# A change to a kernel

A Trainium2 kernel in raw Bass. Each change is traced through the code before it is run; then its result is given, and at the end why.

## The inputs

From the reference program:

~~~python
D_MODEL = 1024
BATCH = 1
SEQ = 256
DEPTH = 2
DEC_BATCH = 8
DEC_SEQ = 1
PAST_LEN = 1024
PAGE_SIZE = 128
N_A_LAYERS = DEPTH // 2
N_B_LAYERS = DEPTH - N_A_LAYERS
A_HEADS = 4
A_INNER = 2 * D_MODEL
A_HEAD_DIM = A_INNER // A_HEADS
A_CONV_W = 4
A_CHUNK = 64
B_HEADS = 16
B_KV_HEADS = 4
B_GROUP = B_HEADS // B_KV_HEADS
B_HEAD_DIM = D_MODEL // B_HEADS
WINDOW = 128
N_BUCKETS = 32
MAX_DISTANCE = 128
P_HEADS = 8
N_KEYS = 128
N_EXPERTS = N_KEYS * N_KEYS
D_KEY = 256
P_TOPK = 16
P_BLOCK = 128
DN_ALPHA = (2 * DEPTH) ** 0.25
DN_BETA = (8 * DEPTH) ** -0.25
LN_EPS = 1e-5
NEG_INF = -1e30
kernel_name = 'yoco_mlstm_swa_sink_peer_step'
~~~

The reference program's inputs, by name, type and shape:

~~~text
x_prompt: float32 [1, 256, 1024]
x_sample: float32 [8, 1, 1024]
state_mlstm_C: float32 [1, 8, 4, 512, 512]
state_mlstm_n: float32 [1, 8, 4, 512]
state_mlstm_m: float32 [1, 8, 4]
state_mlstm_conv: float32 [1, 8, 3, 2048]
cache_k_win: float32 [8, 128, 4, 64]
cache_v_win: float32 [8, 128, 4, 64]
a_w_in: float32 [1, 1024, 4104]
a_b_in: float32 [1, 4104]
a_conv_w: float32 [1, 4, 2048]
a_conv_b: float32 [1, 2048]
a_w_q: float32 [1, 4, 512, 512]
a_w_k: float32 [1, 4, 512, 512]
a_w_v: float32 [1, 4, 512, 512]
a_w_out: float32 [1, 2048, 1024]
kv_w: float32 [1024, 512]
b_w_q: float32 [1, 1024, 1024]
b_w_o: float32 [1, 1024, 1024]
b_sinks: float32 [1, 16]
rel_bias: float32 [32, 16]
ln_mix_g: float32 [2, 1024]
ln_mix_b: float32 [2, 1024]
ln_ffn_g: float32 [2, 1024]
ln_ffn_b: float32 [2, 1024]
peer_w_q: float32 [2, 1024, 2048]
peer_subkeys: float32 [2, 8, 2, 128, 128]
peer_u: float32 [2, 16384, 1024]
peer_v: float32 [2, 16384, 1024]
~~~

## The kernel

This version passes the check below. Parts that the changes do not touch are left out, as marked.

~~~python
from contextlib import ExitStack
import numpy as np
import concourse.bass as bass
from concourse import mybir
F32 = mybir.dt.float32
U32 = mybir.dt.uint32
ALU = mybir.AluOpType
ACT = mybir.ActivationFunctionType
AX = mybir.AxisListType
P = 128
D = 1024
TP = 256
NSM = 8
T = TP + NSM
DC = D // P
INNER = 2048
IC = INNER // P
HA = 4
DH = INNER // HA
HC = DH // P
# ... lines 21 to 23 left out
HB = 16
HD = 64
WINDOW = 128
NB = 32
PH = 8
NK = 128
TOPK = 16
DEPTH = 2
ALPHA = (2 * DEPTH) ** 0.25
# ... lines 33 to 35 left out
RING = 4
XPW = 3 + TP + 4 * NSM
BIASW = 3 * WINDOW
U_IN = 0
U_QKV = U_IN + 2 * IC
U_OUT = U_QKV + 6 * HA
U_PQ = [U_OUT + 2 * DC, 0]
U_U = [U_PQ[0] + 2 * PH, 0]
U_V = [U_U[0] + NK, 0]
U_KV = U_V[0] + NK
U_BQ = U_KV + 4
U_BO = U_BQ + DC
U_PQ[1] = U_BO + DC
U_U[1] = U_PQ[1] + 2 * PH
U_V[1] = U_U[1] + NK
N_UNITS = U_V[1] + NK
PHASES = [("pool", U_IN, U_QKV), ("pe", U_QKV, U_PQ[0]), ("pool", U_PQ[0], U_V[0]), ("dve", U_V[0], U_KV),
          ("pe", U_KV, U_BQ), ("pool", U_BQ, U_BO), ("pe", U_BO, U_PQ[1]), ("pool", U_PQ[1], U_V[1]),
          ("dve", U_V[1], N_UNITS)]
def _before(n, *kinds):
    return sum(max(0, min(n, b) - a) for kind, a, b in PHASES if kind in kinds)
def n_split(n):
    return _before(n, "pool", "dve")
COLS = {}
_at = 0
for _n, _c in (("mix_g", 2 * DC), ("mix_b", 2 * DC), ("ffn_g", 2 * DC), ("ffn_b", 2 * DC), ("eps", 1)):
# ... lines 62 to 66 left out
for _n, _c in (("b_in", 2 * IC), ("conv_w", CONV_W * IC), ("conv_b", IC), ("causal", P), ("fold", NSM)):
# ... lines 68 to 71 left out
_at = 0
for _n, _c in (("ident", P), ("iota", P), ("ones", P)):
    CONSTS[_n] = (_at, _c)
# ... lines 75 to 83 stand in the diff
def build(nc, io):
    with ExitStack() as ctx:
        _build(nc, io, ctx)
def _build(nc, io, ctx):
    def sb(name, shape, dt=F32):
        return ctx.enter_context(nc.sbuf_tensor(name, shape, dt))
    sems = {}
    def sem(name):
        if name not in sems:
            sems[name] = ctx.enter_context(nc.semaphore(name))
        return sems[name]
    f32r = mybir.dt.float32r
    n_big, n_x = NK * T, DC * T
    sizes = [("big", n_big), ("raw", RING * 1024), ("halves", 4096), ("xh", n_x), ("xl", n_x), ("scb", 4096),
             ("top", 528 + 2 * 256 + 2 * 128 + 384 + 768), ("const", NCONST), ("cols", NCOLS)]
# ... lines 99 to 110 left out
    big = area("big")
# ... lines 112 to 115 left out
    xh = rounded("xh", "xh", [P, DC, T])
    xl = rounded("xl", "xl", [P, DC, T])
    wsplit = rounded("wsplit", "scb", [P, 4, 2, T])
    xh_f, xl_f, split_f, wsplit_f = (v[:].bitcast(F32) for v in (xh, xl, split, wsplit))
# ... lines 120 to 122 left out
    def col(name, i):
        return cols[:, COLS[name][0] + i:COLS[name][0] + i + 1]
    ident, iota, ones = cst("ident"), cst("iota"), cst("ones")
# ... lines 126 to 141 left out
    top = area("top")
    carve = carver(top)
    tmp = carve(528)
# ... lines 145 to 156 left out
    pa = ctx.enter_context(nc.psum_tensor("pa", [P, 4, 512], F32))
    pb = ctx.enter_context(nc.psum_tensor("pb", [P, 4, 512], F32))
    carve = carver(big)
    so = carve(IC, T)
# ... lines 161 to 189 left out
    xc = big[:, n_big - IC * T:].rearrange("p (c t) -> p c t", t=T)
# ... lines 191 to 195 left out
    carve = carver(top)
# ... lines 197 to 205 left out
    carve = carver(big)
# ... lines 207 to 212 left out
    bias = carve(HB, 2 * WINDOW)
# ... lines 214 to 216 left out
    ot = carve(DC, T)
# ... lines 218 to 220 left out
    mx = carve(2, 4)
    sx = carve(2, 4)
    dx = carve(2, 4)
# ... lines 224 to 232 stand in the diff
    scores = scb.rearrange("p (a h n) -> p a h n", a=2, n=NK)
    score_of = [scores[:, 0], scores[:, 1], pb[:, :, :].rearrange("p b (h n) -> p (b h) n", n=NK)]
    hot = scb.rearrange("p (s k t n) -> p s k t n", s=2, k=2, t=8)
    landed = [sem(f"unit_landed_{k}") for k in range(RING)]
    units_used = sem("units_used")
    halves_used = sem("halves_used")
    high_done = sem("high_done")
    low_done = {k: sem(f"low_done_{k}") for k in ("pool", "dve")}
# ... lines 241 to 253 stand in the diff
        sp.dma_start(x, io["x"]).then_inc(sem("x_in"), 16)
        for k in range(RING):
            sp.dma_start(ring[:, k, :], io["units"][k]).then_inc(landed[k], 16)
# ... lines 257 to 264 left out
        for kind, a, b in PHASES:
            done = _before(a, kind)
            b = min(b, N_UNITS - RING)
            with sp.Fori(0, (b - a) // RING) as it:
                for k in range(RING):
                    if kind == "pe":
                        sp.wait_ge(units_used, it * RING + (done + k + 1))
                    else:
                        sp.wait_ge(low_done[kind], it * (2 * RING) + 2 * (done + k + 1))
                    sp.dma_start(ring[:, k, :], io["units"][it * RING + (a + RING + k)]).then_inc(landed[k], 16)
    @block.tensor
    def _(pe):
        unit = [0]
        group = [0]
        def mm(out, lhs, rhs, start=True, stop=True):
            return pe.matmul(out, lhs, rhs, start=start, stop=stop)
        def next_unit():
            n = unit[0]
            pe.wait_ge(landed[n % RING], 16 * (n // RING + 1))
            unit[0] += 1
            return ring[:, n % RING, :]
        def next_bank():
            g = group[0]
            if g >= 4:
                pe.wait_ge(evacuated, g - 3)
            group[0] += 1
            return pa[:, g % 4, :]
        def project(src, n_tiles):
            for _ in range(n_tiles):
                w = next_unit()
                out = next_bank()
                for k in range(DC):
                    last = mm(out[:, 0:T], w[:, k * P:(k + 1) * P], src[:, k, :], k == 0, k == DC - 1)
                last.then_inc(units_used, 1)
        def three(out, w_set, w_at, high, low, first, last):
            w = slice(w_at, w_at + P)
# ... lines 301 to 330 stand in the diff
                if a:
                    pe.wait_ge(sem("scores_copied"), 2 * L + a)
                for h in range(2 * PH):
                    last = mm(pb[0:n, h // 4, (h % 4) * NK:(h % 4 + 1) * NK], pq[:, h, t0:t0 + n], skeys[:, h, :])
                last.then_inc(sem("scores_done"), 1)
            base, g0 = unit[0], group[0]
            low0 = 2 * _before(base, "pool")
            assert base % RING == 0 and base == U_U[L]
            def u_unit(it, i):
                pe.wait_ge(evacuated, it * RING + (g0 + i - 3))
                x_tile(pa[:, (g0 + i) % 4, 0:T], "pool", it * (2 * RING) + (low0 + 2 * i + 2), n_split(base) + i)
            with pe.Fori(0, TURN_AT // RING) as it:
# ... lines 343 to 345 left out
            for a, (t0, n) in enumerate(TILES):
                for b, src in enumerate((sel_i, sel_j)):
                    pe.transpose(pb[:, b, t0:t0 + n], src[0:n, a, :], ident[0:n, 0:n])
# ... lines 349 to 351 left out
            for i in range(TURN_AT, SPREAD_AT):
# ... lines 353 to 374 left out
            unit[0] += NK
            group[0] += NK
            pe.wait_ge(sem("gates_applied"), n0 + SETS)
            pe.wait_ge(evacuated, group[0])
            base = unit[0]
            low0 = 2 * _before(base, "dve")
            def y_unit(low_count, w_count, k, first=False, last=False):
                pe.wait_ge(sem("w_low"), w_count)
                for half in range(2):
                    pe.wait_ge(low_done["dve"], low_count - 1 + half)
                    for c in range(4):
                        out = (pa, pb)[half][:, c, 0:T]
                        ins = three(out, 2 * (k % 2) + half, c * P, wsplit[:, k, 0, :], wsplit[:, k, 1, :], first, last)
# ... lines 388 to 396 left out
            unit[0] += NK
# ... lines 398 to 401 left out
            for k in range(DC):
                last = mm(pb[0:HA, g, 0:T], w_gate[:, k, g * HA:(g + 1) * HA], x[:, k, :], k == 0, k == DC - 1)
# ... lines 404 to 411 stand in the diff
            pe.transpose(pb[:, 2, 8 + s * HA:8 + (s + 1) * HA], rows[0:HA, 7, s * P:(s + 1) * P], ident[0:HA, 0:HA])
        pe.transpose(pb[:, 2, 16:20], em_row[0:HA].rearrange("p a b -> p (a b)"), ident[0:HA, 0:HA])
# ... lines 414 to 416 left out
        def head_project(h):
            if h >= 2:
                pe.wait_ge(sem("head_done"), h - 1)
            if h == 0:
                pe.wait_ge(sem("conv_done"), IC)
            for part in range(2):
                for _ in range(2):
                    w = next_unit()
                    for m in range(2):
                        out = next_bank()
# ... lines 427 to 429 left out
                    last.then_inc(units_used, 1)
            if h == 0:
                pe.wait_ge(sem("gate_cols_kept"), 1)
            for u in range(2):
                w = next_unit()
                for k in range(2):
                    kk = 2 * u + k
                    src = xp[:, h * HC + kk, :]
                    rhs = w[:, k * DH:(k + 1) * DH]
                    mm(pb[:, 0, :], src[:, 3:3 + P], rhs, kk == 0, kk == HC - 1)
                    mm(pb[:, 1, :], src[:, 3 + P:3 + TP], rhs, kk == 0, kk == HC - 1)
                    last = mm(pb[0:NSM, 2, :], src[:, TP + 6:XPW:4], rhs, kk == 0, kk == HC - 1)
                last.then_inc(units_used, 1)
        def head_prompt(h):
# ... lines 444 to 459 left out
            mm(pb[:, 3, P:TP], ones[:, 0:P], p1, False, True).then_inc(sem("den_done"), 1)
# ... lines 461 to 506 left out
        for h in range(HA):
            if h:
                pe.wait_ge(sem("head_gated"), h)
            if h + 1 < HA:
                head_project(h + 1)
# ... lines 512 to 529 stand in the diff
            for k in range(4):
                kk = 4 * u + k
                rhs = w[:, k * 256:(k + 1) * 256]
                mm(pb[:, 0, 0:256], x[:, kk, 0:P], rhs, kk == 0, kk == DC - 1)
# ... lines 534 to 540 stand in the diff
        def att_scores(i):
            blk, g4 = groups[i]
            if i >= 2:
                pe.wait_ge(sem("att_scored"), i - 1)
            for e in range(4):
                half, c = e // 2, 2 * g4 + e % 2
                r = slice(half * HD, (half + 1) * HD)
                nk = P * (blk + 1)
                last = mm(pa[:, 2 * (i % 2) + e // 2, (e % 2) * 256:(e % 2) * 256 + nk],
                          qb[r, c, blk * P:(blk + 1) * P], ktb[r, c // 4, 0:nk])
            last.then_inc(sem("att_scores"), 1)
        def att_values(i):
# ... lines 553 to 564 left out
            for e in range(4):
                half, c = e // 2, 2 * g4 + e % 2
                g = 2 * (c // 4) + half
                for s in range(blk + 1):
                    last = mm(pb[half * HD:(half + 1) * HD, 2, (e % 2) * P:(e % 2 + 1) * P],
# ... lines 570 to 587 left out
        for b in range(NSM):
            for G in range(2):
                o = 256 + (b * 2 + G) * 8
# ... lines 591 to 597 stand in the diff
    @block.scalar
    def _(act):
        group = [0]
        chain = [0]
        def link(ins):
            chain[0] += 1
            ins.then_inc(sem("act_chain"), 1)
            act.wait_ge(sem("act_chain"), chain[0])
        def bank(units):
            kind = [k for k, a, b in PHASES if a < units <= b][0]
            if kind == "pe":
                act.wait_ge(units_used, _before(units, "pe"))
            else:
                act.wait_ge(halves_used, 2 * n_split(units))
            group[0] += 1
            return pa[:, (group[0] - 1) % 4, 0:T]
        def high(slot, n, count, landed_count, used_count=None):
            act.wait_ge(landed[slot], landed_count)
            for half in range(2):
                if used_count is not None:
                    act.wait_ge(halves_used, used_count + half)
                nc.scalar.copy(split[:, 2 * (n % 2) + half, 0, :], ring[:, slot, half * 512:(half + 1) * 512]).then_inc(
                    high_done, 1)
        def high_at(u):
            n = n_split(u)
            high(u % RING, n, 0, 16 * (u // RING + 1), 2 * n - 3 if n >= 2 else None)
        def high_loop(it, u):
# ... lines 625 to 638 stand in the diff
                src = bank(U_PQ[L] + h + 1)
                high_at(U_PQ[L] + h + 2)
                nc.scalar.copy(pq[:, h, :], src).then_inc(evacuated, 1)
            for a, (t0, n) in enumerate(TILES[0:2]):
                act.wait_ge(sem("scores_done"), 3 * L + a + 1)
                nc.scalar.copy(score_of[a].rearrange("p h n -> p (h n)"),
                               pb[:, :, :].rearrange("p b n -> p (b n)")).then_inc(sem("scores_copied"), 1)
            g0 = group[0]
# ... lines 647 to 661 stand in the diff
                last = nc.scalar.activation(v, v, ACT.Exp)
            last.then_inc(sem("best_exp"), 1)
            for i in range(EXP_AT, SPREAD_AT):
                u_row(0, i)
            act.wait_ge(sem("choice_kept"), L + 1)
            for k in range(RING):
                u_row(0, SPREAD_AT + k)
            with act.Fori(1, (NK - SPREAD_AT) // RING) as it:
                for k in range(RING):
                    u_row(it, SPREAD_AT + k)
            group[0] += NK
            act.wait_ge(sem("row_gated"), n_r + NK - SPREAD_AT)
            act.wait_ge(sem("gates_applied"), SETS * (L + 1))
            n0 = n_split(U_V[L])
            def w_high(it, i):
                if it is not None:
                    act.wait_ge(halves_used, it * (2 * RING) + 2 * (n0 + i - 3))
                nc.scalar.copy(wsplit[:, i % 4, 0, :], big[:, bass.ds(it * (4 * T) + i * T, T)] if it is not None
                               else w3[:, i, :]).then_inc(sem("w_high"), 1)
# ... lines 681 to 687 left out
                    high_loop(it, U_V[L] + k + 2)
                    w_high(it, k + 2)
            for k in range(2):
# ... lines 691 to 697 stand in the diff
        act.wait_ge(sem("gate_pre"), 1)
        nc.scalar.activation(rows[0:HA, 0, 0:T], pb[0:HA, 0, 0:T], ACT.Identity, bias=b_rows[0:HA, 0:1]).then_inc(
            sem("gate_i"), 1)
        link(nc.scalar.activation(rows[0:HA, 1, 0:T], pb[0:HA, 1, 0:T], ACT.Identity, bias=b_rows[0:HA, 1:2]))
        link(nc.scalar.activation(rows[0:HA, 2, 0:T], rows[0:HA, 1, 0:T], ACT.Abs))
        link(nc.scalar.activation(rows[0:HA, 2, 0:T], rows[0:HA, 2, 0:T], ACT.Exp, scale=-1.0))
        nc.scalar.activation(rows[0:HA, 2, 0:T], rows[0:HA, 2, 0:T], ACT.Ln, bias=1.0).then_inc(sem("gate_soft"), 1)
        act.wait_ge(sem("gate_scanned"), 1)
        nc.scalar.activation(rows[0:HA, 6, 0:T], rows[0:HA, 6, 0:T], ACT.Exp, scale=-1.0)
        nc.scalar.activation(em_row[0:HA], em_row[0:HA], ACT.Exp, scale=-1.0)
        nc.scalar.activation(rows[0:HA, 7, :], rows[0:HA, 7, :], ACT.Exp).then_inc(sem("gate_exps"), 1)
        act.wait_ge(sem("cols_in"), 32)
        def silu(c):
            act.wait_ge(sem("conv_summed"), c + 1)
            acc = conv_acc[:, c % 2, :]
            nc.scalar.activation(xc[:, c, 0:TP], acc[:, 0:TP], ACT.Silu, bias=col_a("conv_b", c))
            nc.scalar.activation(xc[:, c, TP:T], acc[:, TP + 3:XPW - 3:4], ACT.Silu,
                                 bias=col_a("conv_b", c)).then_inc(sem("conv_done"), 1)
        for c in range(IC):
            src = bank(U_IN + c + 1)
            high_at(U_IN + c + 2)
            b = col_a("b_in", c)
            nc.scalar.activation(xp[:, c, 3:3 + TP], src[:, 0:TP], ACT.Identity, bias=b)
            nc.scalar.activation(xp[:, c, TP + 6:XPW:4], src[:, TP:T], ACT.Identity, bias=b).then_inc(evacuated, 1)
            if c:
                silu(c - 1)
        silu(IC - 1)
        for c in range(IC):
            src = bank(U_IN + IC + c + 1)
            if c < IC - 2:
                high_at(U_IN + IC + c + 2)
            nc.scalar.activation(so[:, c, :], src, ACT.Sigmoid, bias=col_a("b_in", IC + c)).then_inc(evacuated, 1)
        def head_keep(h):
# ... lines 731 to 734 left out
            for i, (dst, scale) in enumerate(((qt, 1.0), (kt, DH ** -0.5))):
                for m in range(HC):
                    src = bank(n + 2 * i + m // 2 + 1)
                    nc.scalar.mul(dst[:, h % 2, m, :], src, scale).then_inc(evacuated, 1)
            act.wait_ge(units_used, _before(n + 6, "pe"))
            for s in range(2):
                nc.scalar.copy(vn[:, h % 2, s, :], pb[:, s, :])
            nc.scalar.copy(vs[0:NSM, h % 2, :], pb[0:NSM, 2, :]).then_inc(sem("v_kept"), 1)
        head_keep(0)
        for h in range(HA):
# ... lines 745 to 755 left out
            for c in range(HC):
                act.wait_ge(sem("c_done"), HC * h + c + 1)
                nc.scalar.copy(c_out[:, c, :], pb[:, 2 + c % 2, :]).then_inc(sem("c_kept"), 1)
            act.wait_ge(sem("n_done"), h + 1)
            nc.scalar.copy(n_prompt[:, h, :], pb[:, 0, 0:HC]).then_inc(sem("n_kept"), 1)
            for b in range(NSM):
                n = NSM * h + b
                act.wait_ge(sem(f"state_in_{n % 3}"), 16 * (n // 3 + 1))
                v = cs[:, n % 3].rearrange("p c e -> p (c e)")
# ... lines 765 to 773 stand in the diff
        x_high(1)
        peer(0)
        norm(1)
        x_high(2)
        for c in range(2):
            src = bank(U_KV + c + 1)
            nc.scalar.copy(ktb[:, c, :], src).then_inc(evacuated, 1)
        act.wait_ge(units_used, _before(U_KV + 4, "pe"))
        for s in range(2):
            nc.scalar.copy(vnb[:, s, :], pb[:, s, 0:256])
        nc.scalar.copy(vsb[0:NSM, :], pb[0:NSM, 2, 0:256]).then_inc(sem("vb_kept"), 1)
        high_at(U_BQ)
        high_at(U_BQ + 1)
        for c in range(DC):
            src = bank(U_BQ + c + 1)
            if c < DC - 2:
                high_at(U_BQ + c + 2)
            nc.scalar.copy(qb[:, c, :], src).then_inc(evacuated, 1)
        for i in range(8):
# ... lines 793 to 798 left out
            src = pb[:, 0:2, :].rearrange("p b (e s q) -> p (b e) s q", e=2, s=2)
            nc.scalar.copy(pt[:, i % 2, :, 0:nb, :], src[:, :, 0:nb, :]).then_inc(sem("att_turned_kept"), 1)
# ... lines 801 to 816 stand in the diff
    def _(dve):
        V = nc.vector
        chain = [0]
        def link(ins):
# ... lines 821 to 854 stand in the diff
                dve.wait_ge(high_done, count + half)
                V.tensor_tensor(split[:, 2 * (n % 2) + half, 1, :], ring[:, slot, o],
                                split_f[:, 2 * (n % 2) + half, 0, :], ALU.subtract).then_inc(low_done["dve"], 1)
# ... lines 858 to 869 left out
        def choose(L, a, n):
            if a < 2:
                dve.wait_ge(sem("scores_copied"), 2 * L + a + 1)
            else:
                dve.wait_ge(sem("scores_done"), 3 * L + 3)
            sc = score_of[a][0:n]
            top16([sc[:, h] for h in range(2 * PH)], [top_s[0:n, h] for h in range(2 * PH)],
                  [top_iu[0:n, h] for h in range(2 * PH)], n)
            ts = top_s[0:n].rearrange("p (h two) k -> p h two k", two=2)
            cand = sc.rearrange("p (h two) (b c) -> p h (two b) c", two=2, c=TOPK)
            for h in range(PH):
                last = V.tensor_tensor(cand[:, h], ts[:, h, 0, :].rearrange("p (k o) -> p k o", o=1).to_broadcast(
                    [n, TOPK, TOPK]), ts[:, h, 1:2, :].to_broadcast([n, TOPK, TOPK]), ALU.add)
# ... lines 883 to 886 left out
            top16([flat[:, h] for h in range(PH)], [bs[:, h] for h in range(PH)],
                  [best_u[0:n, h] for h in range(PH)], n)
            i16 = iota[0:n, 0:TOPK].rearrange("p (o k) -> p o k", o=1).to_broadcast([n, TOPK, TOPK])
            tf = top_if[0:n].rearrange("p (h two) k -> p h two k", two=2)
            eq = tmp[0:n, 0:512].rearrange("p (h k r) -> p h k r", h=2, r=TOPK)
            for half, (dst, op, arg) in enumerate(((sel_i, ALU.logical_shift_right, 4), (sel_j, ALU.bitwise_and, 15))):
                link(V.tensor_scalar(rank_u[0:n], best_u[0:n], arg, None, op))
                link(V.tensor_copy(rank_f[0:n], rank_u[0:n]))
                for hq in range(PH // 2):
                    for e in range(2):
                        last = V.tensor_tensor(eq[:, e], rank_f[0:n, 2 * hq + e, :].rearrange(
                            "p (k o) -> p k o", o=1).to_broadcast([n, TOPK, TOPK]), i16, ALU.is_equal)
                    link(last)
                    for e in range(2):
                        last = V.tensor_tensor(eq[:, e], eq[:, e], tf[:, 2 * hq + e, half:half + 1, :].to_broadcast(
                            [n, TOPK, TOPK]), ALU.mult)
                    link(last)
                    link(V.tensor_reduce(dst[0:n, a, 32 * hq:32 * (hq + 1)],
                                         tmp[0:n, 0:512].rearrange("p (k r) -> p k r", r=TOPK), AX.X, ALU.add))
            V.tensor_copy(gsum[0:n, a, :], bs[:, :, 0])
            link(V.engine_nop())
# ... lines 908 to 917 stand in the diff
            link(last)
            for a, (t0, n) in enumerate(TILES):
                last = V.reciprocal(gsum[0:n, a, :], gsum[0:n, a, :])
            link(last)
            for a, (t0, n) in enumerate(TILES):
                last = V.tensor_tensor(best_s[0:n, a], best_s[0:n, a], gsum[0:n, a, :].rearrange(
                    "p (h o) -> p h o", o=1).to_broadcast([n, PH, TOPK]), ALU.mult)
# ... lines 925 to 928 left out
            def one_hots(it, s):
                for t in range(8):
                    c = it * 16 + (8 * s + t)
                    i_col, j_col, g_col = (turned[:, r, bass.ds(c, 1)] for r in range(3))
                    V.tensor_scalar(hot[:, s % 2, 1, t, :], iota, j_col, None, ALU.is_equal)
                    last = V.tensor_scalar(hot[:, s % 2, 0, t, :], iota, i_col, g_col, ALU.is_equal, ALU.mult)
                last.then_inc(sem("hot"), 1)
            def apply(it, s):
                dve.wait_ge(sem("gates_spread"), it * 2 + (n0 + s + 1))
                w = w3[:, :, bass.ds(it * 16 + 8 * s, 8)]
                g = gate_bank(s % 2).rearrange("p b (t i) -> p i (b t)", t=4)
                V.tensor_tensor(w, w, g, ALU.mult).then_inc(sem("gates_applied"), 1)
            def take_row(it, i, sets):
                dve.wait_ge(evacuated, it * RING + (peer_groups[L] - NK + i + 1))
                dve.wait_ge(sem("gates_applied"), sets)
                w = big[:, bass.ds(it * (4 * T) + i * T, T)]
# ... lines 945 to 950 stand in the diff
                dve.wait_ge(evacuated, peer_groups[L] - NK + SPREAD_AT + 2 * s)
                if s:
# ... lines 953 to 956 left out
                for k in range(2):
                    take_row(0, SPREAD_AT + 2 * s + k, n0 + s + 1)
            with dve.Fori(1, SETS // 2) as it:
                for s in range(2):
# ... lines 961 to 964 left out
                    for k in range(2):
                        take_row(it, SPREAD_AT + 2 * s + k, it * 2 + (n0 + s + 1))
            dve.wait_ge(sem("row_gated"), n_r + SPREAD_TO - SPREAD_AT)
# ... lines 968 to 970 left out
            nv = n_split(U_V[L])
# ... lines 972 to 974 left out
            def w_low(it, i):
                dve.wait_ge(sem("w_high"), it * RING + (n_w + i + 1))
                V.tensor_tensor(wsplit[:, i % 4, 1, :], big[:, bass.ds(it * (4 * T) + i * T, T)],
                                wsplit_f[:, i % 4, 0, :], ALU.subtract).then_inc(sem("w_low"), 1)
# ... lines 979 to 984 left out
                    w_low(it, k + 2)
            for k in range(2):
# ... lines 987 to 995 stand in the diff
        V.tensor_copy(rt[0:HB, WINDOW:2 * WINDOW], pb[0:HB, 2, 0:WINDOW]).then_inc(sem("bias_rows_kept"), 1)
        V.memset(qm, 0.0)
# ... lines 998 to 1004 left out
        link(V.scalar_tensor_tensor(r(1), r(1), 0.0, r(2), ALU.min, ALU.subtract))
        link(V.memset(r(5), 1.0))
        link(V.tensor_tensor_scan(r(3, 0, TP), r(5, 0, TP), r(1, 0, TP), 0.0, ALU.mult, ALU.add))
        link(V.tensor_tensor(r(4, 0, TP), r(0, 0, TP), r(3, 0, TP), ALU.subtract))
        link(V.tensor_tensor_scan(r(2, 0, TP), r(5, 0, TP), r(4, 0, TP), 0.0, ALU.mult, ALU.max))
        V.tensor_scalar(r(5, 0, TP), r(2, 0, TP), -1.0, None, ALU.mult)
        V.tensor_tensor(r(6, 0, TP), r(3, 0, TP), r(2, 0, TP), ALU.add)
        V.tensor_scalar(r(7, 0, TP), r(4, 0, TP), r(2, TP - 1, TP), None, ALU.subtract)
        link(V.tensor_tensor(r(3, TP, T), r(1, TP, T), m_in[0:HA, :], ALU.add))
        link(V.tensor_tensor(r(6, TP, T), r(3, TP, T), r(0, TP, T), ALU.max))
        V.tensor_tensor(r(7, TP, T), r(0, TP, T), r(6, TP, T), ALU.subtract)
        V.tensor_copy(em_row[0:HA, :, 0:NSM], R[:, 6:7, TP:T].to_broadcast([HA, 4, NSM]))
        V.tensor_copy(m_out[0:HA, 0:1], r(6, TP - 1, TP))
        V.tensor_copy(m_out[0:HA, 1:1 + NSM], r(6, TP, T)).then_inc(sem("m_kept"), 1)
        V.tensor_tensor(r(7, T, T + NSM), r(3, TP, T), r(6, TP, T), ALU.subtract).then_inc(sem("gate_scanned"), 1)
        dve.wait_ge(sem("cols_in"), 32)
        N = XPW - 3
        for c in range(IC):
            acc = conv_acc[:, c % 2, :]
            dve.wait_ge(evacuated, c + 1)
            if c >= 2:
                dve.wait_ge(sem("conv_done"), c - 1)
            link(V.tensor_scalar(acc, xp[:, c, 3:3 + N], col_a("conv_w", 3 * IC + c), None, ALU.mult))
# ... lines 1028 to 1042 left out
        for h in range(HA):
# ... lines 1044 to 1047 left out
            V.tensor_scalar(p1, pb[:, 3, P:TP], gcol[:, HA + h:HA + h + 1], 0.0, ALU.add, ALU.min).then_inc(
# ... lines 1049 to 1056 left out
            V.tensor_tensor(p1, p1, pb[:, 2, TP:TP + P], ALU.mult).then_inc(sem("weights_t"), 1)
# ... lines 1058 to 1061 left out
            link(V.tensor_tensor(hn, pb[:, 0:2, :].rearrange("p b (c t) -> p (b c) t", t=TP),
                                 den.rearrange("p (o t) -> p o t", o=1).to_broadcast([P, HC, TP]), ALU.mult))
            sov = so[:, h * HC:(h + 1) * HC, 0:TP]
            V.tensor_tensor(sov, sov, hn, ALU.mult).then_inc(sem("num_used"), 1)
# ... lines 1066 to 1069 left out
            ws = sg[:, h, 0:NSM].rearrange("p (o b) -> p o b", o=1).to_broadcast([P, HC, NSM])
            wd = sg[:, h, NSM:2 * NSM].rearrange("p (o b) -> p o b", o=1).to_broadcast([P, HC, NSM])
            V.tensor_tensor(kws, k[:, :, TP:T], ws, ALU.mult)
            for c in range(HC):
                V.tensor_copy(qm[:, c].rearrange("p a b -> p (a b)")[:, 0:NSM * 33 - 32:33], q[:, c, TP:T])
            link(V.tensor_tensor(n_new[:, h], n_in[:, h], wd, ALU.mult))
            link(V.tensor_tensor(n_new[:, h], n_new[:, h], kws, ALU.add))
            for a in range(4):
                last = V.tensor_tensor(qn[:, :, a, 0:NSM], q[:, :, TP:T], n_new[:, h], ALU.mult)
            last.then_inc(sem("sample_ready"), 1)
            for b in range(NSM):
# ... lines 1081 to 1083 left out
                for c in range(HC):
                    st = cs[:, n % 3, c, :]
                    last = V.scalar_tensor_tensor(st, pb[:, 2 + b % 2, :], kws[:, c, b:b + 1], st,
                                                  ALU.mult, ALU.add)
# ... lines 1088 to 1092 left out
            V.tensor_scalar(hs, pb[:, 1, :], den_s[:, 1:2], None, ALU.mult).then_inc(
                sem("h_sample"), 1)
            dve.wait_ge(sem("head_done"), h + 1)
# ... lines 1096 to 1106 stand in the diff
        dve.wait_ge(evacuated, bq_groups)
        link(V.engine_nop())
        pitch = big.ap[0][0]
        for half in range(2):
            rr = slice(half * HD, (half + 1) * HD)
            base = qbd[rr, 0, 0, 2 * half:2 * half + 1]
            for G in range(2):
                dst = bass.AP(base.tensor, base.offset + G * (P + 8),
# ... lines 1115 to 1118 left out
        for i in range(8):
# ... lines 1120 to 1125 left out
            src = pa[:, 2 * (i % 2):2 * (i % 2) + 2, :].rearrange("p b (e k) -> p (b e) k", e=2)[:, :, 0:nk]
            link(V.scalar_tensor_tensor(s4, src, HD ** -0.5, bias[:, 4 * g4:4 * g4 + 4, 2 * P - nk:2 * P],
                                        ALU.mult, ALU.add))
# ... lines 1129 to 1132 left out
            V.tensor_tensor(dn, sk, m, ALU.subtract)
            V.tensor_tensor(s4, s4, m.rearrange("p (e o) -> p e o", o=1).to_broadcast([P, 4, nk]),
                            ALU.subtract).then_inc(sem("att_shifted"), 1)
            dve.wait_ge(sem("att_exp"), i + 1)
            link(V.tensor_reduce(sx[:, i % 2, :], s4, AX.X, ALU.add))
            link(V.tensor_tensor(dn, dn, sx[:, i % 2, :], ALU.add))
            link(V.reciprocal(dn, dn))
            V.tensor_tensor(s4, s4, dn.rearrange("p (e o) -> p e o", o=1).to_broadcast([P, 4, nk]),
                            ALU.mult).then_inc(sem("att_probs"), 1)
            dve.wait_ge(sem("att_out"), i + 1)
            V.tensor_copy(ot[:, 2 * g4:2 * g4 + 2, blk * P:(blk + 1) * P],
                          pb[:, 2, 0:2 * P].rearrange("p (c q) -> p c q", c=2)).then_inc(sem("att_out_kept"), 1)
        dve.wait_ge(sem("att_s_scores"), 1)
        link(V.scalar_tensor_tensor(ss_s, pb[:, 3, 0:WINDOW], HD ** -0.5, bias_s, ALU.mult, ALU.add))
        link(V.tensor_reduce(small_s[:, 0:1], ss_s, AX.X, ALU.max))
        link(V.tensor_tensor(small_s[:, 0:1], small_s[:, 0:1], sink_s, ALU.max))
        V.tensor_tensor(small_s[:, 1:2], sink_s, small_s[:, 0:1], ALU.subtract)
        V.tensor_scalar(ss_s, ss_s, small_s[:, 0:1], None, ALU.subtract).then_inc(sem("att_s_shifted"), 1)
        dve.wait_ge(sem("att_s_exp"), 1)
        link(V.tensor_reduce(small_s[:, 2:3], ss_s, AX.X, ALU.add))
        link(V.tensor_tensor(small_s[:, 2:3], small_s[:, 2:3], small_s[:, 1:2], ALU.add))
        link(V.reciprocal(small_s[:, 3:4], small_s[:, 2:3]))
        V.tensor_scalar(ss_s, ss_s, small_s[:, 3:4], None, ALU.mult).then_inc(sem("att_s_probs"), 1)
        dve.wait_ge(sem("att_s_turned"), 1)
        V.tensor_copy(pt_s, pb[:, 3, 128:256]).then_inc(sem("att_s_kept"), 1)
        dve.wait_ge(sem("att_s_out"), 1)
        for half in range(2):
            rr = slice(half * HD, (half + 1) * HD)
# ... lines 1161 to 1168 stand in the diff
    def _(pool):
        def lows(a, b):
            n0 = n_split(a)
            with pool.Fori(0, (b - a) // RING) as it:
                for k in range(RING):
                    for half in range(2):
                        v, o = 2 * ((n0 + k) % 2) + half, slice(half * 512, (half + 1) * 512)
                        pool.wait_ge(high_done, it * (2 * RING) + (2 * (n0 + k) + half + 1))
                        nc.gpsimd.tensor_tensor(split[:, v, 1, :], ring[:, (a + k) % RING, o], split_f[:, v, 0, :],
                                                ALU.subtract).then_inc(low_done["pool"], 1)
# ... lines 1179 to 1181 left out
        pool.dma_start(io["bias_rows"], rt[0:HB, :].rearrange("p (o w) -> p o w", o=1).to_broadcast(
# ... lines 1183 to 1206 left out
        pool.wait_ge(sem("small_out"), 64)
        pool.wait_ge(sem("c_stored"), 16 * HA)
        for s in range(3):
# ... lines 1210 to 1219 stand in the diff
        br = io["bias_rows"]
        pool.dma_start(bias, bass.AP(br.tensor, br.offset + WINDOW - 1,
                                     [[BIASW - 1, P], [P * BIASW, HB], [1, 2 * WINDOW]])).then_inc(sem("bias_b_in"), 16)
        pool.dma_start(bias_s, bass.AP(br.tensor, br.offset + WINDOW,
                                       [[0, NSM], [P * BIASW, HB], [1, WINDOW]])).then_inc(sem("bias_b_in"), 16)
        sk = io["sinks"]
        pool.dma_start(sink, bass.AP(sk.tensor, sk.offset, [[0, P], [1, HB]])).then_inc(sem("bias_b_in"), 16)
        pool.dma_start(sink_s, bass.AP(sk.tensor, sk.offset, [[0, NSM], [1, HB], [1, 1]])).then_inc(
# ... lines 1228 to 1232 left out
        lows(U_BQ, U_BO)
        pool.wait_ge(sem("window_ready"), 1)
        pool.dma_start(io["k_sample"], kw).then_inc(sem("win_out"), 16)
# ... lines 1236 to 1242 stand in the diff
    return [4 * (2 * (c // 4) + half) + c % 4 for c in range(DC) for half in range(2)]
def _row_order():
    return [_head_order()[2 * (2 * a + c) + half] for a in range(DC // 2) for half in range(2) for c in range(2)]
def _constants():
# ... lines 1247 to 1254 left out
    put("ones", np.ones((P, P), f))
# ... lines 1256 to 1270 left out
def kernel(x_prompt, x_sample, state_mlstm_C, state_mlstm_n, state_mlstm_m, state_mlstm_conv,
# ... lines 1272 to 1281 left out
    units = np.empty((N_UNITS, P, 1024), f)
# ... lines 1283 to 1298 left out
    for L in range(2):
# ... lines 1300 to 1369 left out
~~~

## The check

Each version is built for the chip and then run in the instruction-level simulator with its race detector on. The run must end, and the outputs must be finite and agree with the reference within bounds. A version can fail by a data race, a semaphore race, a deadlock, NaN or inf, wrong values, a read of memory that it has not written, or a refusal by the build. The simulator fills memory that was never written with NaN and refuses most reads of bytes that still belong to an earlier tile. The race detector takes semaphore waits and drains, with what follows from them, as order. Queue order serves between TensorE's matmuls and transposes, except in the row-tile case below; on another engine it does not order a compute instruction's write after an earlier compute instruction's read, whatever the distance. It also counts as data races, when nothing orders them, two engines on one PSUM bank and 32-partition quadrant, reads included; two matmuls from different row tiles of one tiling mode into one bank and quadrant; and two Pool instructions in which different Q7 cores both read or both write the same 16 partitions, the cores being counted from each operand's start partition. A wait on an engine's compute instruction covers its earlier compute instructions. Most reads of SBUF or PSUM bytes last written under another tensor's name are refused, padding included.

## Change 1, to the kernel above

~~~diff
--- before.py
+++ after.py
@@ -75,9 +75,9 @@
     _at += _c
 NCONST = _at
 SETS = T // 8
-EXP_AT = 52
-TURN_AT = 56
-SPREAD_AT = 60
+EXP_AT = 56
+TURN_AT = 60
+SPREAD_AT = 64
 SPREAD_TO = SPREAD_AT + 4 * (SETS // 2)
 assert SETS % 2 == 1 and SPREAD_TO <= NK and all(n % RING == 0 for n in (EXP_AT, TURN_AT, SPREAD_AT, NK))
 TILES = [(0, P), (P, P), (TP, NSM)]
@@ -224,9 +224,9 @@
     ss_s = carve(WINDOW)
     pt_s = carve(P)
     small_s = carve(4)
-    sub, sq, x = (big[:, n_big - k * n_x:n_big - (k - 1) * n_x].rearrange("p (c t) -> p c t", t=T)
-                  for k in (3, 2, 1))
-    rstd = tmp[:, 0:T]
+    sq, x = (big[:, n_big - k * n_x:n_big - (k - 1) * n_x].rearrange("p (c t) -> p c t", t=T) for k in (2, 1))
+    res = top[:, 0:n_x].rearrange("p (c t) -> p c t", t=T)
+    rstd = top[:, n_x:n_x + T]
     w3 = big.rearrange("p (i t) -> p i t", t=T)
     skeys = big[:, (NK - 5 * PH) * T:(NK - 5 * PH) * T + 2 * PH * NK].rearrange("p (h n) -> p h n", n=NK)
     pq = w3[:, NK - 4 * PH:NK - 2 * PH, :]
@@ -241,13 +241,12 @@
     evacuated = sem("bank_evacuated")
     def gate_bank(s):
         return pb[:, 2 * s:2 * s + 2, :]
-    out_groups = 2 * IC + HA * 2 * HC + DC
+    out_groups = 2 * IC + HA * 2 * HC
     peer_total = 2 * PH + NK
     peer_groups = [out_groups + peer_total, 0]
     kv_groups = peer_groups[0] + 2
     bq_groups = kv_groups + DC
-    bo_groups = bq_groups + DC
-    peer_groups[1] = bo_groups + peer_total
+    peer_groups[1] = bq_groups + peer_total
     block = ctx.enter_context(nc.Block())
     @block.sync
     def _(sp):
@@ -301,30 +300,47 @@
             mm(out, split[:, w_set, 0, w], high, first, False)
             mm(out, split[:, w_set, 0, w], low, False, False)
             return mm(out, split[:, w_set, 1, w], high, False, last)
-        def x_tile(out, kind, low_count, k):
+        def x_tile(out, kind, low_count, k, x_count=None):
             for half in range(2):
                 pe.wait_ge(low_done[kind], low_count - 1 + half)
                 for c in range(4):
                     kk = 4 * half + c
+                    if x_count is not None:
+                        pe.wait_ge(sem("x_ready"), x_count + kk + 1)
                     last = three(out, 2 * (k % 2) + half, c * P, xh[:, kk, :], xl[:, kk, :], kk == 0, kk == DC - 1)
                 last.then_inc(halves_used, 1)
-        def project_x(n_tiles):
+        def project_x(n_tiles, norms):
             for k in range(n_tiles):
                 out = next_bank()
-                x_tile(out[:, 0:T], "pool", 2 * _before(unit[0] + 1, "pool"), n_split(unit[0]))
+                x_tile(out[:, 0:T], "pool", 2 * _before(unit[0] + 1, "pool"), n_split(unit[0]),
+                       None if k else DC * norms)
                 unit[0] += 1
+        def add_up(li, k):
+            pe.wait_ge(sem("ln_sum"), DC * li + k + 1)
+            return mm(pb[:, 0, 0:T], ones, x[:, k, :], k == 0, k == DC - 1)
+        def project_back(li, src, n_units):
+            pe.wait_ge(evacuated, group[0])
+            for m in range(DC):
+                if m >= 4:
+                    pe.wait_ge(sem("ln_sum"), DC * li + m - 3)
+                for u in range(n_units):
+                    w = next_unit()
+                    for k in range(DC):
+                        last = mm(pa[:, m % 4, 0:T], w[:, k * P:(k + 1) * P], src[:, u * DC + k, :],
+                                  u == 0 and k == 0, u == n_units - 1 and k == DC - 1)
+                    last.then_inc(units_used, 1)
+                if m >= 2:
+                    add_up(li, m - 2)
         def norm(li):
-            pe.wait_ge(sem("ln_sum"), li + 1)
+            for k in range(0 if li % 2 else DC - 2, DC):
+                last = add_up(li, k)
+            last.then_inc(sem("ln_mean"), 1)
             for k in range(DC):
-                last = mm(pb[:, 0, 0:T], ones, x[:, k, :], k == 0, k == DC - 1)
-            last.then_inc(sem("ln_mean"), 1)
-            pe.wait_ge(sem("ln_square"), li + 1)
-            for k in range(DC):
+                pe.wait_ge(sem("ln_square"), DC * li + k + 1)
                 last = mm(pb[:, 1, 0:T], ones, sq[:, k, :], k == 0, k == DC - 1)
             last.then_inc(sem("ln_var"), 1)
         def peer(L):
-            pe.wait_ge(sem("x_ready"), 2 * L + 2)
-            project_x(2 * PH)
+            project_x(2 * PH, 2 * L + 1)
             pe.wait_ge(sem("skeys_in"), 16 * (L + 1))
             pe.wait_ge(evacuated, group[0])
             for a, (t0, n) in enumerate(TILES):
@@ -404,8 +420,7 @@
         last.then_inc(sem("gate_pre"), 1)
         pe.wait_ge(sem("bias_in"), 32)
         mm(pb[0:HB, 2, 0:WINDOW], relb[0:NB, :], onehot[0:NB, :]).then_inc(sem("bias_rows"), 1)
-        pe.wait_ge(sem("x_ready"), 1)
-        project_x(2 * IC)
+        project_x(2 * IC, 0)
         pe.wait_ge(sem("gate_exps"), 1)
         for s in range(2):
             pe.transpose(pb[:, 2, s * HA:(s + 1) * HA], rows[0:HA, 4, s * P:(s + 1) * P], ident[0:HA, 0:HA])
@@ -512,18 +527,11 @@
             head_prompt(h)
             head_sample(h)
         pe.wait_ge(sem("head_gated"), HA)
-        for m in range(DC):
-            out = next_bank()
-            for half in range(2):
-                w = next_unit()
-                for k in range(DC):
-                    last = mm(out[:, 0:T], w[:, k * P:(k + 1) * P], so[:, half * DC + k, :],
-                              half == 0 and k == 0, half == 1 and k == DC - 1)
-                last.then_inc(units_used, 1)
+        project_back(0, so, 2)
         norm(0)
         peer(0)
         norm(1)
-        pe.wait_ge(sem("x_ready"), 3)
+        pe.wait_ge(sem("x_full"), 2 * DC)
         project(x, 2)
         for u in range(2):
             w = next_unit()
@@ -534,7 +542,7 @@
                 mm(pb[:, 1, 0:256], x[:, kk, P:TP], rhs, kk == 0, kk == DC - 1)
                 last = mm(pb[0:NSM, 2, 0:256], x[:, kk, TP:T], rhs, kk == 0, kk == DC - 1)
             last.then_inc(units_used, 1)
-        project_x(DC)
+        project_x(DC, 2)
         pe.wait_ge(evacuated, group[0])
         pe.wait_ge(sem("vb_kept"), 1)
         groups = [(blk, g4) for blk in range(2) for g4 in range(4)]
@@ -591,7 +599,7 @@
                 last = mm(pb[:, 3, o:o + 8], vw[:, b, G * P:(G + 1) * P], pt_s[:, b * 16 + G * 8:b * 16 + G * 8 + 8])
         last.then_inc(sem("att_s_out"), 1)
         pe.wait_ge(sem("ot_ready"), 1)
-        project(ot, DC)
+        project_back(2, ot, 1)
         norm(2)
         peer(1)
         norm(3)
@@ -625,14 +633,17 @@
             n = n_split(u)
             high(u % RING, n, 0, it * 16 + 16 * (u // RING + 1), it * (2 * RING) + (2 * n - 3))
         def norm(li):
-            act.wait_ge(sem("ln_centred"), li + 1)
-            nc.scalar.activation(sq, x, ACT.Square).then_inc(sem("ln_square"), 1)
+            for c in range(DC):
+                act.wait_ge(sem("ln_centred"), DC * li + c + 1)
+                nc.scalar.activation(sq[:, c, :], x[:, c, :], ACT.Square).then_inc(sem("ln_square"), 1)
             act.wait_ge(sem("ln_var"), li + 1)
             nc.scalar.activation(rstd, pb[:, 1, 0:T], ACT.Sqrt, bias=col("eps", 0), scale=1.0 / D).then_inc(
                 sem("ln_std"), 1)
         def x_high(n):
-            act.wait_ge(sem("x_full"), n)
-            nc.scalar.copy(xh[:, :, :], x).then_inc(sem("x_high"), 1)
+            for c in range(DC):
+                if n:
+                    act.wait_ge(sem("x_full"), DC * (n - 1) + c + 1)
+                nc.scalar.copy(xh[:, c, :], x[:, c, :]).then_inc(sem("x_high"), 1)
         def peer(L):
             act.wait_ge(sem("skeys_in"), 16 * (L + 1))
             for h in range(2 * PH):
@@ -647,15 +658,19 @@
             def u_row(it, i):
                 high_loop(it, U_U[L] + i + 2)
                 if i >= SPREAD_AT:
-                    if not (L == 0 and isinstance(it, int) and i < SPREAD_AT + RING):
+                    if L or i >= SPREAD_AT + RING or not isinstance(it, int):
                         act.wait_ge(sem("row_gated"), it * RING + (n_r + i - SPREAD_AT - 3))
                 act.wait_ge(halves_used, it * (2 * RING) + 2 * n_split(U_U[L] + i + 1))
                 out = gelu[:, i % RING, :] if i >= SPREAD_AT else big[:, bass.ds(it * (4 * T) + i * T, T)]
                 nc.scalar.activation(out, pa[:, (g0 + i) % 4, 0:T], ACT.Gelu).then_inc(evacuated, 1)
             n_r = (NK - SPREAD_AT) * L
+            act.wait_ge(sem("scores_done"), 3 * L + 3)
+            ones_t = ones[:, 0:T // 3].rearrange("p (o n) -> p o n", o=1).to_broadcast([P, 3, T // 3])
             with act.Fori(0, EXP_AT // RING) as it:
                 for k in range(RING):
                     u_row(it, k)
+                    row = big[:, bass.ds(it * (4 * T) + (SPREAD_AT + k) * T, T)]
+                    nc.scalar.copy(row.rearrange("p (o n) -> p o n", o=3), ones_t).then_inc(sem("ones_written"), 1)
             act.wait_ge(sem("best_shifted"), L + 1)
             for a, (t0, n) in enumerate(TILES):
                 v = best_s[0:n, a].rearrange("p h k -> p (h k)")
@@ -691,7 +706,7 @@
                 high_at(U_V[L] + NK - RING + k + 2)
                 w_high(NK // RING - 1, k + 2)
         act.wait_ge(sem("x_in"), 16)
-        nc.scalar.copy(xh[:, :, :], x).then_inc(sem("x_high"), 1)
+        x_high(0)
         high_at(U_IN)
         high_at(U_IN + 1)
         act.wait_ge(sem("gate_in"), 80)
@@ -765,9 +780,6 @@
                 nc.scalar.mul(v, v, sg[:, h, NSM + b:NSM + b + 1]).then_inc(sem("state_decayed"), 1)
             act.wait_ge(sem("den_s_done"), h + 1)
             nc.scalar.activation(den_s[:, 0:1], pb[:, 0, 4:5], ACT.Abs).then_inc(sem("den_s_kept"), 1)
-        for m in range(DC):
-            src = bank(U_OUT + 2 * (m + 1))
-            nc.scalar.copy(sub[:, m, :], src).then_inc(evacuated, 1)
         norm(0)
         high_at(U_PQ[0])
         high_at(U_PQ[0] + 1)
@@ -801,16 +813,13 @@
         act.wait_ge(sem("att_s_shifted"), 1)
         nc.scalar.activation(ss_s, ss_s, ACT.Exp)
         nc.scalar.activation(small_s[:, 1:2], small_s[:, 1:2], ACT.Exp).then_inc(sem("att_s_exp"), 1)
-        for m in range(DC):
-            src = bank(U_BO + m + 1)
-            nc.scalar.copy(sub[:, m, :], src).then_inc(evacuated, 1)
         norm(2)
         high_at(U_PQ[1])
         high_at(U_PQ[1] + 1)
         x_high(3)
         peer(1)
         norm(3)
-        act.wait_ge(sem("x_full"), 4)
+        act.wait_ge(sem("x_full"), 4 * DC)
         act.dma_start(io["y"], x).then_inc(sem("y_out"), 16)
         act.wait_ge(sem("y_out"), 16)
     @block.vector
@@ -821,34 +830,40 @@
             chain[0] += 1
             ins.then_inc(sem("dve_chain"), 1)
             dve.wait_ge(sem("dve_chain"), chain[0])
-        def norm(li, gn, bn, L):
-            if li % 2 == 0:
-                link(V.scalar_tensor_tensor(x, xh_f, ALPHA, sub, ALU.mult, ALU.add))
-            else:
-                for b, bank in enumerate((pa, pb)):
-                    last = V.scalar_tensor_tensor(x[:, 4 * b:4 * b + 4, :], xh_f[:, 4 * b:4 * b + 4, :], ALPHA,
-                                                  bank[:, :, 0:T], ALU.mult, ALU.add)
-                link(last)
-            V.scalar_tensor_tensor(x, xl_f, ALPHA, x, ALU.mult, ALU.add).then_inc(sem("ln_sum"), 1)
-            dve.wait_ge(sem("ln_sum"), li + 1)
+        def residual():
+            link(V.tensor_scalar(res, xh_f, ALPHA, None, ALU.mult))
+            link(V.scalar_tensor_tensor(res, xl_f, ALPHA, res, ALU.mult, ALU.add))
+        def norm(li, gn, bn, L, units=None):
+            for c in range(DC):
+                if units is not None:
+                    dve.wait_ge(units_used, _before(units[0] + units[1] * (c + 1), "pe"))
+                out = pa[:, c % 4, 0:T] if units is not None or c < 4 else pb[:, c % 4, 0:T]
+                V.tensor_tensor(x[:, c, :], out, res[:, c, :], ALU.add).then_inc(sem("ln_sum"), 1)
+            dve.wait_ge(sem("ln_sum"), DC * (li + 1))
             dve.wait_ge(sem("ln_mean"), li + 1)
-            V.scalar_tensor_tensor(x, pb[:, 0:1, 0:T].to_broadcast([P, DC, T]), -1.0 / D, x, ALU.mult,
-                                   ALU.add).then_inc(sem("ln_centred"), 1)
-            dve.wait_ge(sem("ln_centred"), li + 1)
+            for c in range(DC):
+                V.scalar_tensor_tensor(x[:, c, :], pb[:, 0, 0:T], -1.0 / D, x[:, c, :], ALU.mult,
+                                       ALU.add).then_inc(sem("ln_centred"), 1)
+            dve.wait_ge(sem("ln_centred"), DC * (li + 1))
             dve.wait_ge(sem("ln_std"), li + 1)
             link(V.reciprocal(rstd, rstd))
-            link(V.tensor_tensor(x, x, rstd.rearrange("p (o t) -> p o t", o=1).to_broadcast([P, DC, T]), ALU.mult))
+            def scale(c):
+                V.tensor_tensor(x[:, c, :], x[:, c, :], rstd, ALU.mult).then_inc(sem("ln_scaled"), 1)
+            scale(0)
             for c in range(DC):
-                last = V.tensor_scalar(x[:, c, :], x[:, c, :], col(gn, L * DC + c), col(bn, L * DC + c),
-                                       ALU.mult, ALU.add)
-            last.then_inc(sem("x_full"), 1)
-            dve.wait_ge(sem("x_full"), li + 1)
+                if c + 1 < DC:
+                    scale(c + 1)
+                dve.wait_ge(sem("ln_scaled"), DC * li + c + 1)
+                V.tensor_scalar(x[:, c, :], x[:, c, :], col(gn, L * DC + c), col(bn, L * DC + c),
+                                ALU.mult, ALU.add).then_inc(sem("x_full"), 1)
+            dve.wait_ge(sem("x_full"), DC * (li + 1))
             if li < 3:
-                x_low(li + 2)
+                x_low(li + 1)
         def x_low(n):
-            dve.wait_ge(sem("x_high"), n)
-            V.tensor_tensor(xl[:, :, :], x, xh_f, ALU.subtract).then_inc(sem("x_ready"), 1)
-            dve.wait_ge(sem("x_ready"), n)
+            for c in range(DC):
+                dve.wait_ge(sem("x_high"), DC * n + c + 1)
+                V.tensor_tensor(xl[:, c, :], x[:, c, :], xh_f[:, c, :], ALU.subtract).then_inc(sem("x_ready"), 1)
+            dve.wait_ge(sem("x_ready"), DC * (n + 1))
         def low(slot, n, count):
             for half in range(2):
                 o = slice(half * 512, (half + 1) * 512)
@@ -908,10 +923,11 @@
             link(V.tensor_tensor(bs, bs, gsum[0:n, a, :].rearrange("p (h o) -> p h o", o=1).to_broadcast(
                 [n, PH, TOPK]), ALU.subtract))
         def peer(L):
+            dve.wait_ge(sem("scores_done"), 3 * L + 3)
+            V.memset(w3[:, SPREAD_AT + EXP_AT:, :], 1.0)
             for a in (2, 0, 1):
                 choose(L, a, TILES[a][1])
             V.engine_nop().then_inc(sem("best_shifted"), 1)
-            V.memset(w3[:, SPREAD_AT:, :], 1.0)
             dve.wait_ge(sem("best_exp"), L + 1)
             for a, (t0, n) in enumerate(TILES):
                 last = V.tensor_reduce(gsum[0:n, a, :], best_s[0:n, a], AX.X, ALU.add)
@@ -945,6 +961,7 @@
                 V.tensor_tensor(w, w, gelu[:, i % RING, :], ALU.mult).then_inc(sem("row_gated"), 1)
             n0 = SETS * L
             n_r = (NK - SPREAD_AT) * L
+            dve.wait_ge(sem("ones_written"), EXP_AT * (L + 1))
             one_hots(0, 0)
             one_hots(0, 1)
             for s in range(2):
@@ -987,9 +1004,10 @@
                 u = nv + NK - RING + k + 2
                 low((U_V[L] + k + 2) % RING, u, 2 * u + 1)
                 w_low(NK // RING - 1, k + 2)
+            residual()
             dve.wait_ge(halves_used, 2 * (nv + NK))
         dve.wait_ge(sem("x_in"), 16)
-        x_low(1)
+        x_low(0)
         V.memset(em_row[0:HA], 0.0)
         link(V.memset(rt[0:HB, :], NEG))
         dve.wait_ge(sem("bias_rows"), 1)
@@ -1096,11 +1114,12 @@
             sov = so[:, h * HC:(h + 1) * HC, TP:T]
             V.tensor_tensor(sov, sov, pb[:, 0, 8:8 + HC * NSM].rearrange("p (c b) -> p c b", b=NSM),
                             ALU.mult).then_inc(sem("head_gated"), 1)
-        dve.wait_ge(evacuated, out_groups)
-        norm(0, "mix_g", "mix_b", 0)
+        residual()
+        norm(0, "mix_g", "mix_b", 0, (U_OUT, 2))
         peer(0)
         norm(1, "ffn_g", "ffn_b", 0)
         V.memset(qbd, 0.0)
+        residual()
         dve.wait_ge(evacuated, kv_groups)
         dve.wait_ge(sem("kw_in"), 16)
         V.tensor_copy(kw[:, :, :, WINDOW - 1], ktb[:, :, TP:T]).then_inc(sem("window_ready"), 1)
@@ -1161,8 +1180,7 @@
             src = pb[rr, 3, 256:256 + NSM * 16].rearrange("p (b a h c) -> p a c b h", b=NSM, h=2, c=2)
             last = V.tensor_copy(ot[rr, :, TP:T].rearrange("p (a c) b -> p a c b", c=2), src[:, :, :, :, half])
         last.then_inc(sem("ot_ready"), 1)
-        dve.wait_ge(evacuated, bo_groups)
-        norm(2, "mix_g", "mix_b", 1)
+        norm(2, "mix_g", "mix_b", 1, (U_BO, 1))
         peer(1)
         norm(3, "ffn_g", "ffn_b", 1)
     @block.gpsimd
@@ -1210,10 +1228,10 @@
             pool.wait_ge(sem(f"state_out_{s}"), 16 * ((NSM * HA - s + 2) // 3))
         def load_skeys(L):
             pool.dma_start(skeys, io["skeys"][L]).then_inc(sem("skeys_in"), 16)
-        pool.wait_ge(sem("ln_sum"), 1)
+        pool.wait_ge(sem("ln_sum"), DC)
         load_skeys(0)
         lows(U_PQ[0], U_V[0])
-        pool.wait_ge(sem("ln_sum"), 2)
+        pool.wait_ge(sem("ln_sum"), 2 * DC)
         pool.dma_start(kw[:, :, :, 0:WINDOW - 1], io["kw_in"]).then_inc(sem("kw_in"), 16)
         pool.dma_start(vw[0:WINDOW - 1], io["vw_in"]).then_inc(sem("vw_in"), 16)
         pool.wait_ge(sem("bias_stored"), 16)
@@ -1236,7 +1254,7 @@
         pool.wait_ge(sem("vw_in"), 32)
         pool.dma_start(io["v_sample"], vw).then_inc(sem("win_out"), 16)
         pool.wait_ge(sem("win_out"), 64)
-        pool.wait_ge(sem("ln_sum"), 3)
+        pool.wait_ge(sem("ln_sum"), 3 * DC)
         load_skeys(1)
         lows(U_PQ[1], U_V[1])
 def _head_order():
~~~

### Trace

1. Hunks in diff order.
   - Constants: `EXP_AT` 56, `TURN_AT` 60, `SPREAD_AT` 64.
   - Buffers: `sub` goes; `res` and `rstd` become `top[:, 0:2112]` and `top[:, 2112:2376]`.
   - Group counts: `out_groups` loses `DC`, `bo_groups` goes.
   - PE: `x_tile` gains `x_count` (`x_ready` per chunk); `project_x` gains `norms`; new `add_up` (into `pb[:, 0]`) and `project_back` (into `pa`, not counted by `next_bank`); `norm` waits per chunk.
   - PE call sites: U_IN, U_OUT, KV, BQ and BO use the new forms.
   - ACT: `norm` and `x_high` per chunk; `u_row` condition reworded; rows of ones copied, `ones_written`; the two `sub` copy loops go.
   - DVE: `residual`, per-chunk `norm` and `x_low`, `peer` memset reduced and moved, wait on `ones_written`, new calls.
   - Pool: `ln_sum` waits multiplied by `DC`.

2. Constants. T = 264 and SETS = 33, so SPREAD_TO = 64 + 64 = 128, which meets `SPREAD_TO <= NK`. All four row counts are multiples of 4. ACT's second loop runs `it` 1 to 15, rows 68 to 127. The code for rows past SPREAD_TO is left out; its range is now empty. The asserts hold.

3. Space. `top` holds 528 + 512 + 256 + 384 + 768 = 2448 floats. `res` ends at 2112 and `rstd` at 2376, so both fit. `res` spans the old `tmp`. In `peer`, `residual()` is issued after the last `w_low`; `turned`, the `sel` buffers and `best_s` are past use by then, since `take_row` and `gates_applied` precede it. At the first call it follows head 3's `head_gated`. What the second `carver(top)` holds, and whether an output DMA still reads it there, is in lines left out, so that point is not decided.

4. Group counts. U_IN gives 32 groups and the heads 4 * 8 = 32, so `out_groups` = 64. `project_back` adds none, and ACT's matching `bank` calls are gone too. Peer 0 ends at 64 + 144 = 208, kv at 210, BQ at 218, peer 1 at 362. All agree. The reuse of `pa` after `project_back` (group 64 waits only for `evacuated` 61) is covered by the first tile's `x_ready` wait, which follows DVE's `ln_sum` reads.

5. First `x_ready` use. `project_x(2 * IC, 0)` waits 1 to 8; `x_low(0)` gives those after `x_high` 1 to 8, with no `x_full` wait because n is 0. Peer 0 waits 9 to 16, from `x_low(1)`. BQ waits 17 to 24, peer 1 25 to 32. Later tiles follow in TensorE program order. Closed.

6. `norm(0)` with `project_back(0, so, 2)`. Trip m = 0 writes `pa` bank 0 after `evacuated` 64. DVE chunk 0 waits for `units_used` through unit U_OUT + 1 and reads bank 0. At m = 2 the PE calls `add_up(0, 0)`, waiting `ln_sum` 1, which needs only m = 0: no cycle. At m = 4 bank 0 is rewritten after `ln_sum` 1, the read of bank 0. At m = 7, bank 3 waits `ln_sum` 4. Then `norm` adds k = 6 and 7. `add_up` writes `pb` bank 0, and here DVE takes every chunk from `pa`, because `units is not None`. No conflict. `x` overlays the end of `xc`, whose PE reads precede `head_gated`.

7. Rest of a norm. `ln_centred` 1 to 8 lets ACT square each chunk; PE waits `ln_square` per chunk and writes `pb` bank 1 while DVE reads bank 0, different banks. `scale(c + 1)` is issued before the wait for `ln_scaled` 8 * li + c + 1, so the count exists. `x_high(1)` waits `x_full` 1 to 8 and `x_low(1)` waits `x_high` 9 to 16. No deadlock.

8. Rows of ones. Over 14 trips ACT writes rows 64 to 119; the last is 64 + 52 + 3 = 119. DVE memsets rows 120 to 127. `skeys` is rows 88 to 95, `pq` 96 to 111, `sq` 112 to 119, `x` 120 to 127. The last readers are the score matmuls, covered by `scores_done` 3L + 3 on both engines; `x` was split by then, since those scores depend on `xh` and `xl`. `ones[:, 0:88]` broadcast to three makes 264. `apply` comes after `ones_written` 56(L + 1). Closed.

9. `norm(1)`. Where are the peer's results? `y_unit` has `out = (pa, pb)[half][:, c, 0:T]`: chunks 0 to 3 lie in `pa` banks 0 to 3, chunks 4 to 7 in `pb` banks 0 to 3. DVE agrees: with no `units`, `out` is `pb[:, c % 4, 0:T]` for c >= 4. So c = 4 reads `pb` bank 0.

10. Can PE touch `pb` bank 0 before that read? After `peer(0)`, PE runs `norm(1)`: `for k in range(0 if li % 2 else DC - 2, DC)`, so k starts at 0. `add_up(1, 0)` waits `ln_sum` 8 + 0 + 1 = 9. `norm(0)` left the count at 8, so DVE's c = 0 alone makes it 9. PE then issues `mm(pb[:, 0, 0:T], ones, x[:, 0, :], True, False)`, which overwrites the bank that holds chunk 4.

11. Is there another order? DVE's c = 1 to 4 carry no wait when `units` is None, and PE needs 13 before it knows that c = 4 has read; it waits for 13 only at k = 4. The old code had one wait on `ln_sum` after the whole sum, which covered every read of `pb`; the per-chunk wait replaces that. PE's write of bank 0 and DVE's read at c = 4 are unordered, on one bank and all quadrants. The Trainium skill's PSUM page says engines must be kept apart per bank and quadrant, and that a collision gives wrong data. The partial sum would also spoil chunk 4's value.

12. Other places. `norm(3)` has the same pattern (`ln_sum` 25 against a need of 29). `norm(2)` takes all from `pa` and is like step 6. Pool's waits at 8, 16 and 24 match the whole sums.

13. Forecast. The paths up to peer 0 close as far as the printed lines reach, apart from the unseen users of `top` at the first `residual`, which would also be a race. The fault met on every schedule is in `norm(1)`: `add_up(1, 0)` writes `pb[:, 0]` with nothing ordering it against DVE's read of chunk 4. The detector should report a data race before any wrong value is compared.

Verdict before the run: it fails with a data race (chance of passing: 3 in 100).

### Result

The version failed with a data race.

~~~text
PsumBankConflict: PSUM bank conflict (core 0): PE WRITE(pb) and the earlier DVE READ(pb) both use PSUM bank 4, partitions 0-31, and nothing orders them: the earlier instruction is DVE instruction #1939 and engine PE is only synchronized with DVE instructions through #1935.
Prior Instruction I-9537 : DVE TensorTensor out=[dt.float32@big_49_set+32736:[[33792, 128], [1, 264]]] in=[dt.float32@pb_set:[[2048, 128], [1, 264]], dt.float32@top_58_set+1056:[[2448, 128], [1, 264]]] op=AluOpType.add  update:S[ln_sum]++1
Current Instruction I-3724 :  PE Matmult wait:S[ln_sum]>=9 out=[dt.float32@pb_set:[[2048, 128], [1, 264]]] in=[dt.float32@big_49_set+31680:[[33792, 128], [1, 264]], dt.float32@const_52_set+256:[[384, 128], [1, 128]]] start_tensor_calc=True stop_tensor_calc=False tile_size=(128, 128) tile_position=(0, 0) 
~~~

## Trying a fix

Steps 10 and 11 found this: PE's matmul waits only for `ln_sum` 9, DVE instruction #1935, while #1939 reads `pb` bank 0 (PSUM bank 4). A repair must make odd norms wait for `DC * li + 5` before their first `add_up`; this also mends `norm(3)`.

~~~diff
--- before.py
+++ after.py
@@ -333,4 +333,6 @@
                     add_up(li, m - 2)
         def norm(li):
+            if li % 2:
+                pe.wait_ge(sem("ln_sum"), DC * li + 5)
             for k in range(0 if li % 2 else DC - 2, DC):
                 last = add_up(li, k)
~~~

Counts 13 and 29 mean that chunk 4 has been read in `norm(1)` and `norm(3)`. DVE reaches them without PE's sum, so no cycle arises. Chunks 5 to 7 lie in other banks, and the `ln_square` waits protect bank 1. The remaining risk is a later fault hidden so far: the early `residual()` keeps `res` in `top` through attention, whose buffers are partly left out. Chance of passing: 82 in 100.

The patched version passed the check.

The run confirms that waits for 13 and 29 order the sum behind the read of chunk 4 in `norm(1)` and `norm(3)`; the patched version was not run on a chip. The patch cures the fault. The word "must" in the try was too strong: any order that puts PE's first write of `pb` bank 0 behind the read of chunk 4 would serve. The patch gives up the overlap of `add_up` for chunks 0 to 3 with DVE's first adds in odd norms, and keeps the rest of the change. The forecast's doubt about `res` in `top` did not show as a fault.

## Why change 1 failed

The rule is that what PE waits for before its first write to a bank has to cover the other engine's last read of that bank, not only the chunk of `x` it consumes. The Trainium skill's PSUM page gives it by bank and quadrant: a TensorE write and a VectorE read there at the same time raise `PSUM_COLLISION`, with wrong data. Before the change, `ln_sum` rose once per norm, in the odd norms after `link(last)` had covered every read of `pa` and `pb`, and PE waited for `li + 1` before any sum.

An early `add_up` would also overwrite chunk 4. On hardware the results could therefore be wrong; this version was not run there.

The trace in hindsight. The forecast was right, by the real cause: steps 9 to 11 decided it, and they hold. The numbers recount: 64, 208, 210, 218 and 362 groups; 2112 + 264 = 2376 within 2448; 128 rows. Step 12's second fault, `norm(3)`, has the same form, and the patched version removes it with the same wait, since `if li % 2` takes in every odd norm. Step 3 left the users of `top` at the first `residual` open because of left-out lines; the patched version keeps those lines and passes, which settles that doubt for the check. Step 2's empty range for left-out code was an inference.

To carry over. When one wait for a whole pass becomes a wait per chunk, list every bank that the waiting engine writes and check that the waits before its first write to that bank cover the other engines' earlier accesses to it, not only the chunk it consumes.
